# A change to a kernel

A Trainium2 kernel in raw Bass. Each change is traced through the code before it is run; then its result is given, and at the end why.

## The inputs

From the reference program:

~~~python
D_MODEL = 1024
BATCH = 1
SEQ = 512
DEPTH = 1
CHUNK = 64
POOL_WIDTH = D_MODEL // 2
POOL_GROUPS = 4
POOL_GROUP_DIM = POOL_WIDTH // POOL_GROUPS
POOL_WINDOWS = (2, 4, 8, 16)
CONV_WIDTH = D_MODEL // 2
CONV_K = 31
D_FF = 4 * D_MODEL
IN_COLS = POOL_WIDTH + 2 * CONV_WIDTH + 2 * D_MODEL
EPS = 1e-6
NSA_HEADS = 8
NSA_KV_GROUPS = 2
NSA_HPG = NSA_HEADS // NSA_KV_GROUPS
NSA_HEAD_DIM = 64
N_NSA_BRANCH = 3
CMP_LEN = 32
CMP_STRIDE = 16
CMP_HIDDEN = 128
SLC_LEN = 64
SLC_TOPK = 16
WINDOW = 512
Q_BLOCK = 128
FORCE_SCORE = 1.0e4
GLA_HEADS = 4
GLA_DK = 64
GLA_DV = 128
GLA_GATE_RANK = 16
GLA_GATE_TAU = 16.0
GLA_CHUNK = 64
ROPE_THETA = 500000.0
ROPE_DIM = NSA_HEAD_DIM // 4
D_FF_2 = (8 * D_MODEL + 3 * 256 - 1) // (3 * 256) * 256
NEG_INF = -1e30
NSA_Q_COLS = NSA_HEADS * NSA_HEAD_DIM
NSA_KV_COLS = N_NSA_BRANCH * 2 * NSA_KV_GROUPS * NSA_HEAD_DIM
NSA_GATE_COLS = NSA_HEADS * N_NSA_BRANCH
GLA_QK_COLS = GLA_HEADS * GLA_DK
GLA_V_COLS = GLA_HEADS * GLA_DV
def setup_inputs(seed=0):
    out = dict(first_inputs(seed))
    for name, value in second_inputs(seed + 1).items():
        if name != "x":
            out[name + "_2"] = value
    return out
def setup_inputs(seed=0):
    import zlib
    import numpy as np
    out = dict(_drawn_inputs(seed))
    spreads = {}
    factors = {'conv_b': 2.851,
     'conv_ln_b': 5.95,
     'norm_mix_2': 6.48,
     'cmp_pe_k_2': 8.0,
     'cmp_pe_v_2': 38.038,
     'cmp_k_w1_2': 3.97,
     'cmp_k_w2_2': 4.038,
     'gla_gate_b_2': 5.708,
     'gla_norm_2': 8.0,
     'norm_ffn_2': 17.057}
    for name, (base, spread) in spreads.items():
        noise = np.random.default_rng([zlib.crc32(name.encode()), seed]).standard_normal(out[name].shape)
        drawn = base * np.exp(spread * noise) if base else spread * noise
        out[name] = jnp.asarray(drawn.astype(out[name].dtype))
    for name, factor in factors.items():
        out[name] = (out[name] * factor).astype(out[name].dtype)
    return out
~~~

## The kernel

This version passes the check below. Parts that the changes do not touch are left out, as marked.

~~~python
import numpy as np
import concourse.bass as bass
from concourse import mybir
from contextlib import ExitStack
P = 128
T = 512
D = 1024
KT = D // P
TT = T // P
POOL_G = 4
CONV_K = 31
CONV_C = 512
CC = CONV_C // P
EPS = 1e-6
SLAB = 256
HEADS, HD = 8, 64
N_CMP = 31
GLA_H, GLA_DK, GLA_DV = 4, 64, 128
SLC_LEN, SLC_TOPK, WINDOW = 64, 16, 512
assert T <= SLC_LEN * SLC_TOPK and T <= WINDOW
LEVELS = 7
KB = 1024
C2_Q, C2_KV, C2_GATE, C2_QG, C2_KG, C2_VG, C2_LR, C2_RG, C2_MG = 0, 512, 1280, 1304, 1560, 1816, 2328, 2344, 2856
ROWS = [("norm_mix_pre", 8), ("pool_scale", 4), ("conv_b", 4), ("conv_ln_g", 4), ("conv_ln_b", 4),
# ... lines 25 to 32 left out
N_ROWS = _at
class Count:
    def __init__(self, sem):
        self.sem, self.n, self.extra = sem, 0, 0
    def inc(self, ins):
        self.n += 1
        ins.then_inc(self.sem, 1)
    def wait(self, eng, back=0):
        eng.wait_ge(self.sem, self.n - back + self.extra)
    def enter(self, i, per):
        self.extra, self.start, self.per = i * per, self.n, per
    def leave(self, times):
        assert self.n - self.start == self.per, (self.n - self.start, self.per)
        self.n, self.extra = self.start + self.per * times, 0
# ... lines 47 to 78 left out
def build(nc, a, out):
    f32, f32r, bf16 = mybir.dt.float32, mybir.dt.float32r, mybir.dt.bfloat16
    ALU, ACT, AX = mybir.AluOpType, mybir.ActivationFunctionType, mybir.AxisListType
    ADD, SUB, MUL, MAX = ALU.add, ALU.subtract, ALU.mult, ALU.max
    def at(name, shape, dt, kb):
        return nc.alloc_sbuf_tensor_at(name, [P] + shape, dt, offset=16512 + int(kb * KB))
    def f(ap):
        return ap.bitcast(f32)
    XT = at("x_T", [KT, T], f32, 0)
    HHI, HLO = at("h_hi", [KT, T], f32r, 16), at("h_lo", [KT, T], f32r, 32)
    RING = 2
    RAW = [at(f"w_raw{i}", [KT, SLAB], f32, 48 + 8 * i) for i in range(RING)]
    WHI = [at(f"w_hi{i}", [KT, SLAB], f32r, 64 + 8 * i) for i in range(RING)]
    WLO = [at(f"w_lo{i}", [KT, SLAB], f32r, 80 + 8 * i) for i in range(RING)]
    CB = 96
    IDENT = at("ident", [P], f32, CB)
    INV = {n: at(f"inv{n}", [P], f32, CB + 0.5 * (1 + j)) for j, n in enumerate((1024, 512, 128))}
    PV, CW = at("param_cols", [P], f32, CB + 2), at("conv_cols", [P], f32, CB + 2.5)
    RECIP = at("recip", [POOL_G, 16], f32, CB + 3)
    EPSB = at("eps", [1], f32, CB + 3.25)
    SEL = at("group_32nd", [TT], f32, CB + 3.25 + 1 / 32)
    TMP16 = at("pool_head", [16], f32, CB + 3.375)
    ROT = at("rot", [P], f32, CB + 3.5)
    CAUS32, CAUSB = at("causal32", [P], f32, CB + 4), at("causal", [P], bf16, CB + 4.5)
    IDENTB = at("ident_b", [P], bf16, CB + 4.75)
    CMPM32, CMPMB = at("cmp_mask32", [TT, 32], f32, CB + 5), at("cmp_mask", [TT, 32], bf16, CB + 5.5)
    ROWS_T, CROWS_T = at("param_rows", [P], f32, CB + 6), at("conv_rows", [P], f32, CB + 6.5)
    W2G = at("gla_w2", [GLA_H * GLA_DK], f32, CB + 7)
    SB = 105
    SQ = [at(f"sq{i}", [T], f32, SB + 2 * i) for i in range(2)]
    HS = [at(f"h_now{i}", [T], f32, SB + 4 + 2 * i) for i in range(2)]
    SQA, RS, RSTD = (at(n, [T], f32, SB + 8 + 2 * j) for j, n in enumerate(("sq_sum", "root", "rstd")))
    ROOTR, RSTDR = at("root_rows", [P], f32, SB + 10), at("rstd_rows", [P], f32, SB + 10.5)
    R1 = 119.5
    GT = at("gate_tanh", [2 * KT, T], f32, R1)
    XTOK = at("x_tok", [TT, D], f32, R1)
    XSQ = at("x_tok_squares", [D], f32, R1 + 16)
    DIAG = at("rstd_diagonals", [TT, P], f32, R1 + 20)
    SUM4, ROOT4 = at("x_square_sums", [TT], f32, R1 + 22), at("x_rms", [TT], f32, R1 + 22.125)
    VP = at("v_padded", [CC, 30 + T], f32, R1 + 32)
    CV = at("conv_out", [CC, T], f32, R1 + 40.5)
    PHI, PLO = at("pool_hi", [POOL_G, T], f32r, R1 + 48.5), at("pool_lo", [POOL_G, T], f32r, R1 + 56.5)
    UPRAW, UPHI, UPLO = at("up_raw", [KT, SLAB], f32, R1 + 32), at("up_hi", [KT, SLAB], f32r, R1 + 40), at("up_lo", [KT, SLAB], f32r, R1 + 48)
    CHI, CLO = at("conv_hi", [CC, T], f32r, R1 + 64.5), at("conv_lo", [CC, T], f32r, R1 + 72.5)
    PLD = at("pooled", [POOL_G, T], f32, R1 + 64.5)
    UP = [at(f"u_padded{i}", [16 + T], f32, R1 + (72.5, 84.5)[i]) for i in range(2)]
    S2 = [at(f"window_sum{i}", [16 + T], f32, R1 + 74.75 + 2.25 * i) for i in range(2)]
    POOLW = at("pool_w_sb", [POOL_G, P], f32, R1 + 82)
    SG = [at(f"glu_tanh{i}", [T], f32, SB + 4 + 2 * i) for i in range(2)]
    Y = at("y_T", [KT, T], f32, R1 + 66)
    HN = at("h_T", [KT, T], f32, R1 + 66)
    FHI = [at(f"f_hi{i}", [KT, T], f32r, R1 + 32 * i) for i in range(2)]
    FLO = [at(f"f_lo{i}", [KT, T], f32r, R1 + 16 + 32 * i) for i in range(2)]
    RL = [at(f"relu{i}", [T], f32, SB + 4 + 2 * i) for i in range(2)]
    FF = [at(f"f_now{i}", [T], f32, SB + 2 * i) for i in range(2)]
    G = [nc.alloc_psum_tensor(f"gemm{i}", [P, T], f32) for i in range(4)]
    M = [nc.alloc_psum_tensor(f"misc{i}", [P, T], f32) for i in range(4)]
    ctx = ExitStack()
    sems = {}
    def S(name):
        if name not in sems:
            sems[name] = ctx.enter_context(nc.semaphore(name))
        return sems[name]
    raw_ready = [S(f"raw_ready{i}") for i in range(RING)]
    evac = [S(f"evacuated{i}") for i in range(4)]
    PH, s_at, b_at = {}, 0, 0
# ... lines 145 to 149 left out
        PH[name] = (s_at, n, b_at, bps)
        s_at, b_at = s_at + n, b_at + n * bps
    N_SLABS = s_at
    BLOCKS_BEFORE = []
    for s0, n, b0, bps in PH.values():
        BLOCKS_BEFORE += [b0 + j * bps for j in range(n)]
    BLOCKS_BEFORE.append(b_at)
    PIECES = [4 if PH["nsa"][0] + 3 <= s < PH["nsa"][0] + 5 else 2 for s in range(N_SLABS)]
    def raw_full(s):
        return raw_ready[s % RING], 16 * sum(PIECES[s % RING:s + 1:RING])
    def wide(t):
        return t[:].rearrange("p k c -> p (k c)").rearrange("p (k c) -> p k c", c=2 * SLAB)
    def evac_at(m, i=0, per=0):
        return evac[m % 4], m // 4 + 2 + i * (per // 4)
    SECOND_UP = PH["up0"][0] + 1
    def raw_of(s):
        return UPRAW if s == SECOND_UP else RAW[s % RING]
    def hi_of(s):
        return UPHI if s == SECOND_UP else WHI[s % RING]
    def lo_of(s):
        return UPLO if s == SECOND_UP else WLO[s % RING]
    def part(t, s):
        if s == PH["small"][0]:
            return t[:, :, 0:P]
        return t[:, 0:6, :] if s >= PH["fdown2"][0] else t[:]
    def col(name, j=0, h=False):
        return PV[:, ROW0[name] + j:ROW0[name] + j + 1]
    def tiles(ap):
        return ap.rearrange("(k p) c -> p k c", p=P)
# ... lines 179 to 182 left out
    CONST_DMAS = 5
    ONEB, GTH, GATES = at("one", [1], f32, CB + 8), at("gate_tanh_small", [TT, 24], f32, CB + 8.125), at("gates", [TT, 24], f32, CB + 8.5)
    EL = at("gla_chunk_decay", [2, TT], f32, CB + 8.875)
    W1 = [at(f"cmp_w1_{i}", [16, P], f32, R1 + 8 * i) for i in range(2)]
    A = at("gla_attn", [GLA_H, T], f32, R1 + 16)
    OSB = at("gla_out", [GLA_H, T], f32, R1 + 16)
    RG = at("gla_gate", [GLA_H, T], f32, R1 + 24)
    QG, KG = at("q_gla", [2, T], f32, R1 + 32), at("k_gla", [2, T], f32, R1 + 36)
    VG = at("v_gla", [TT, GLA_H, GLA_DV], f32, R1 + 40)
    CUM, SMALL = at("log_decay", [2, T], f32, R1 + 48), at("lr_and_gates", [T], f32, R1 + 52)
    LEVM = at("level_masks", [LEVELS + 1, P], mybir.dt.uint8, R1 + 54)
    LEV32 = at("level_masks32", [LEVELS + 1, P], f32, R1 + 55)
    QL, KL = at("q_level", [2, T], f32, R1 + 55), at("k_level", [2, T], f32, R1 + 59)
    RESET = at("chunk_start", [T], f32, R1 + 59)
    RS4 = at("gla_roots", [T], f32, R1 + 55)
    ONE32 = at("one_32nd", [P], f32, CB + 6.5)
    ST = at("gla_state", [2, 3, GLA_DV], f32, R1 + 63)
    KTOK = at("k_tokens", [TT, GLA_H * GLA_DK], f32, SB + 4)
    VS = [at(f"v_stage{i}", [T], f32, SB + 10 + 2 * i) for i in range(2)]
    QR, QT = at("q_raw", [4, T], f32, R1 + 66), at("q_rope", [4, T], f32, R1 + 32)
    KR, VT = at("k_rope", [2, T], f32, R1 + 74), at("v_tokens", [2, TT, P], f32, R1 + 78)
    RAWC = at("kv_cmp_raw", [2, T], f32, R1 + 82)
    COS, SIN = at("cos", [T], f32, SB + 8), at("sin", [T], f32, R1 + 86)
    OBHI, OBLO = at("ob_hi", [4, T], f32r, R1 + 40), at("ob_lo", [4, T], f32r, R1 + 48)
    Z = at("cmp_windows", [4, T + 32], f32, R1 + 56)
    OA = at("oa_tokens", [TT, HEADS * HD], f32, R1 + 56)
    VBD = at("v_cmp_blocks", [2, 4 * HD], f32, R1 + 82)
    W2 = [at(f"cmp_w2_{i}", [HD], f32, CB + 6 + 0.25 * i) for i in range(2)]
    HX = [at(f"cmp_hidden{i}", [2 * 32], f32, R1 + 64.5 + 0.25 * i) for i in range(2)]
    HT = [at(f"cmp_tanh{i}", [2 * 32], f32, R1 + 65 + 0.25 * i) for i in range(2)]
    HB = at("cmp_bias", [2], f32, R1 + 65.5)
    KC = at("k_cmp", [32], f32, R1 + 65.625)
    KNOW = at("k_now", [T], f32, R1 + 84)
    PC, PCT = at("p_cmp", [TT, HEADS, 32], f32, SB), at("p_cmp_T", [2 * TT, P], f32, SB + 4)
    PB = [at(f"probs{i}", [2, T], f32, SB + 4 * i) for i in range(2)]
    PT = [at(f"probs_T{i}", [T], f32, SB + 8 + 2 * i) for i in range(2)]
    OTMP = at("o_scaled", [T], f32, SB + 12)
    MXC, SMC, FC = (at(n, [TT * HEADS], f32, R1 + 86 + 0.125 * j) for j, n in enumerate(("cmp_max", "cmp_sum", "cmp_factor")))
    NM = [at(f"row_max{i}", [2], f32, R1 + 86.5 + 0.0625 * i) for i in range(2)]
    NG = [at(f"neg_max{i}", [2], f32, R1 + 86.625 + 0.0625 * i) for i in range(2)]
    SUM = [at(f"row_sum{i}", [HEADS], f32, R1 + 86.75 + 0.0625 * i) for i in range(2)]
    FS = at("o_factor", [HEADS], f32, R1 + 86.875)
    OAHI, OALO = at("oa_hi", [4, T], f32r, R1 + 66), at("oa_lo", [4, T], f32r, R1 + 32)
    FG = [at(f"ffn_now{i}", [T], f32, R1 + 82 + 2 * i) for i in range(2)]
    OTK = at("out_tokens", [TT, D], f32, R1)
    XG = at("x_gained", [KT, T], f32, 16)
    ROOT_TOK, RSTD_TOK = at("out_root", [TT], f32, SB + 12), at("out_rstd", [TT], f32, SB + 12.5)
    OUT_BANKS = M[0:3] + [G[(PH["fdown2"][2] + k) % 4] for k in (7, 4, 5, 6)] + M[0:1]
    read = [S(f"misc_read{i}") for i in range(4)]
    DVE_TILES, ACT_TILES = (0, 2, 4, 6, 7), (1, 3, 5)
    H2, F2 = 7 * KT, 4 * KT
    @block.sync
    def _(sp):
        for t in range(TT):
            sp.dma_start(XTOK[:, t, :], a["x"][0, t * P:(t + 1) * P, :]).then_inc(S(f"x_loaded{t}"), 16)
        def load(s, pieces):
            assert len(pieces) == PIECES[s]
            if s >= RING:
                sp.wait_ge(S("lo_done"), s - 1)
            if s == SECOND_UP:
                sp.wait_ge(S("block_full"), PH["wo"][2])
            for dst, src in pieces:
                sp.dma_start(dst, src).then_inc(raw_ready[s % RING], 16)
        def halves(s, w, k0, c0, kts=KT):
            h, raw = kts // 2, raw_of(s)
            return [(raw[:, 0:h, :], w[:, k0:k0 + h, c0:c0 + SLAB]),
                    (raw[:, h:kts, :], w[:, k0 + h:k0 + kts, c0:c0 + SLAB])]
        def run(name, w, k0=0, c0=0, kts=KT):
            s0, n = PH[name][0:2]
            for j in range(n):
                load(s0 + j, halves(s0 + j, w, k0, c0 + SLAB * j, kts))
# ... lines 254 to 272 left out
        s0 = PH["small"][0]
# ... lines 274 to 287 left out
        s0 = PH["branch2"][0]
# ... lines 289 to 294 left out
        def gate_up(name, c0):
            s0, n = PH[name][0:2]
            for i in range(n // 2):
                for j, w in enumerate((w_g, w_u)):
                    load(s0 + j + 2 * i, halves(s0 + j + 2 * i, w, 0, c0 + SLAB * i))
# ... lines 300 to 305 left out
        for k in range(KT):
            if k in DVE_TILES:
                sp.wait_ge(S("out_ready"), DVE_TILES.index(k) + 1)
            else:
                sp.wait_ge(S("odd_out_ready"), ACT_TILES.index(k) + 1)
            sp.dma_start(out[0].rearrange("(t p) c -> p t c", p=P)[:, :, k * P:(k + 1) * P],
                         OTK[:, :, k * P:(k + 1) * P]).then_inc(S("stored"), 16)
        sp.wait_ge(S("stored"), 16 * KT)
    @block.tensor
    def _(pe):
        squares = Count(S("sq_used"))
        def gemm(s, m, kts, col0, hi, lo, ready=None):
            pe.wait_ge(evac[m % 4], m // 4 + 1)
            bank, first = G[m % 4], True
            for n, kt in enumerate(kts):
                if ready:
                    ready(n)
                for w, x in ((WHI, hi), (WHI, lo), (WLO, hi)):
                    last = n == len(kts) - 1 and w is WLO
                    mm = nc.tensor.matmul(bank[:], w[s % RING][:, kt, col0:col0 + P], x(n), start=first, stop=last)
                    first = False
            mm.then_inc(S("block_full"), 1)
        def slab(s, hi, lo, kts=range(KT), ready=None):
            pe.wait_ge(S("lo_done"), s + 1)
            for b in range(2):
                gemm(s, BLOCKS_BEFORE[s] + b, kts, P * b, hi, lo, ready if b == 0 else None)
        def h(t):
            return lambda n: t[:, n, :]
        def h_ready(base):
            return lambda n: pe.wait_ge(S("hlo_ready"), base + n + 1)
        def first_slab(s, blocks, hi_base, lo_base):
            par, m = s % RING, BLOCKS_BEFORE[s]
            pe.wait_ge(S("lo_done"), s + 1)
            for b in range(blocks):
                pe.wait_ge(evac[(m + b) % 4], (m + b) // 4 + 1)
# ... lines 341 to 346 left out
            for b in range(blocks):
                for k in range(KT):
                    pe.wait_ge(S("hlo_ready"), lo_base + k + 1)
                    mm = nc.tensor.matmul(G[(m + b) % 4][:], WHI[par][:, k, P * b:P * b + P], HLO[:, k, :],
                                          start=False, stop=k == KT - 1)
                mm.then_inc(S("block_full"), 1)
        def run(name, hi, lo, kts=range(KT), ready=None, lo_slab=0, slabs=None, new_h=None):
            s0, n, _, _ = PH[name]
            n = slabs or n
            for s in range(s0 + lo_slab, s0 + lo_slab + n):
                if new_h and s == s0 + lo_slab:
                    first_slab(s, 2, *new_h)
                else:
                    slab(s, hi, lo, kts, ready)
        def mean_rows(src, start, stop):
            for j in range(TT):
                mm = nc.tensor.matmul(M[0][32 * j:32 * j + 32, 0:P], INV[1024][:, 0:32], src[:, j * P:(j + 1) * P], start=start, stop=stop)
            return mm
        def spread_rstd(bank, n):
            pe.wait_ge(S("rows_inverted"), n)
            for j in range(TT):
                mm = nc.tensor.matmul(bank[:, j * P:(j + 1) * P], SEL[:, j:j + 1].broadcast_to([P, P]), RSTDR[:], start=True, stop=True)
            mm.then_inc(S("rstd_spread"), 1)
        def mean_of_tiles(width, count, bank, ready_sem, base, done_sem, src=None):
            for k in range(count):
                if ready_sem:
                    pe.wait_ge(ready_sem, base + k + 1)
                x = src[:, k, :] if src is not None else SQ[k % 2][:]
                mm = nc.tensor.matmul(bank[:], INV[width][:], x, start=k == 0, stop=k == count - 1)
                if k < count - 1:
                    squares.inc(mm)
            mm.then_inc(done_sem, 1)
        def mean_of_sum(n, last):
            pe.wait_ge(S("sq_added"), KT * (n + 1))
            nc.tensor.matmul(M[0][:], INV[1024][:], SQA[:], start=True, stop=False)
            pe.wait_ge(*last)
            nc.tensor.matmul(M[0][:], INV[1024][:], SQ[1][:], start=False, stop=True).then_inc(S("mean_ready"), 1)
# ... lines 384 to 397 left out
        nc.tensor.matmul(M[0][:], INV[D][:], DIAG[:].rearrange("p t n -> p (t n)"), start=True, stop=True).then_inc(S("mean_ready"), 1)
# ... lines 399 to 405 left out
        def half_depth(name, j, hi, lo):
            s0, _, b0, _ = PH[name]
            pe.wait_ge(S("lo_done"), s0 + j + 1)
            for b in range(4):
                m = b0 + 4 * j + b
                pe.wait_ge(evac[m % 4], m // 4 + 1)
                for k in range(4):
                    for n, (w, x) in enumerate(((WHI, hi), (WHI, lo), (WLO, hi))):
                        mm = nc.tensor.matmul(G[m % 4][:], wide(w[(s0 + j) % RING])[:, k, P * b:P * b + P], x[:, k, :],
                                              start=k == 0 and n == 0, stop=k == 3 and n == 2)
                mm.then_inc(S("block_full"), 1)
        pe.wait_ge(S("pool_lo_ready"), POOL_G)
        pe.wait_ge(S("conv_done"), CC)
# ... lines 419 to 429 left out
        pe.wait_ge(S("wo_squared"), KT)
        mean_rows(SQ[1][:], False, True).then_inc(S("mean_ready"), 1)
        spread_rstd(M[1], 1)
        hlo += KT
        def first_up():
            s, m = PH["up0"][0], PH["up0"][2]
            pe.wait_ge(S("lo_done"), s + 2)
            for b in range(4):
                pe.wait_ge(evac[(m + b) % 4], (m + b) // 4 + 1)
            for k in range(KT):
                pe.wait_ge(S("hhi_ready"), 2 * KT + k + 1)
                for b in range(4):
                    for w in (hi_of, lo_of):
                        nc.tensor.matmul(G[(m + b) % 4][:], w(s + b // 2)[:, k, P * (b % 2):P * (b % 2) + P], HHI[:, k, :],
                                         start=k == 0 and w is hi_of, stop=False)
                for e in {0: (), 6: (5, 6, 7), 7: ()}.get(k, (k - 1,)):
                    pe.wait_ge(S("x1_squared"), e + 1)
                    mm = mean_rows(Y[:, e, :], e == 0, e == KT - 1)
                    if e == KT - 1:
                        mm.then_inc(S("mean_ready"), 1)
            spread_rstd(M[2], 2)
            for b in range(4):
                for k in range(KT):
                    pe.wait_ge(S("hlo_ready"), hlo + k + 1)
                    mm = nc.tensor.matmul(G[(m + b) % 4][:], hi_of(s + b // 2)[:, k, P * (b % 2):P * (b % 2) + P], HLO[:, k, :],
                                          start=False, stop=k == KT - 1)
                mm.then_inc(S("block_full"), 1)
        first_up()
        run("up0", h(HHI), h(HLO), lo_slab=2, slabs=2)
# ... lines 459 to 468 left out
        def take(b):
            if misc[b].n or misc[b].extra:
                misc[b].wait(pe)
            misc[b].n += 1
            return M[b]
        hlo = H2
        s0, _, m0, _ = PH["small"]
        def plain(j):
            s = s0 + j
            slab(s, h(HHI), h(HLO))
# ... lines 479 to 488 left out
        plain(3)
        def to_tokens(src, bank, sem):
            for t in range(TT):
                mm = nc.tensor.transpose(bank[:, t * P:(t + 1) * P], src[:, t * P:(t + 1) * P], IDENT[:])
            mm.then_inc(S(sem), 1)
        def v_head(hd):
            pe.wait_ge(*evac_at(BLOCKS_BEFORE[s0 + 3] + hd))
            to_tokens(VS[hd % 2], take(hd), "v_T")
# ... lines 497 to 517 left out
        def half(j, b):
            s = s0 + j
            m = BLOCKS_BEFORE[s] + b
            if b == 0:
                pe.wait_ge(S("lo_done"), s + 1)
            gemm(s, m, range(KT), P * b, h(HHI), h(HLO))
        def v_branch(i):
            pe.wait_ge(*evac_at(BLOCKS_BEFORE[s0 + 7] + 3 + 2 * i))
            to_tokens(VS[i], take(0), "vb_T")
        def gate_block(x):
            half(12 + x // 2, x % 2)
# ... lines 529 to 597 left out
        bank = take(0)
# ... lines 599 to 602 left out
        bank = take(1)
# ... lines 604 to 649 left out
        def scores(step, g):
            t, q = step // 4, step % 4
            bank, w = take(g), t * P
            qs = QT[64 * g:64 * g + 64, q, w:w + P]
            nc.tensor.matmul(bank[:, w:w + P], IDENTB[:], CAUSB[:], start=True, stop=False)
            if t:
                nc.tensor.matmul(bank[:, 0:w], qs, KNOW[64 * g:64 * g + 64, 0:w], start=False, stop=False)
            nc.tensor.matmul(bank[:, w:w + P], qs, KNOW[64 * g:64 * g + 64, w:w + P], start=False, stop=True).then_inc(S("scores_full"), 1)
        def transpose_probs(step, g):
            t, q = step // 4, step % 4
            misc[g].wait(pe)
            bank = take(2)
            for kb in range(t + 1):
                mm = nc.tensor.transpose(bank[:, kb * P:(kb + 1) * P], PB[q % 2][:, g, kb * P:(kb + 1) * P], IDENT[:])
            mm.then_inc(S("probs_T_full"), 1)
        def values(i, step, g):
            t, q = step // 4, step % 4
            hd = 4 * g + q
            for kb in range(t + 1):
                mm = nc.tensor.matmul(M[3][:, hd * HD:(hd + 1) * HD], PT[g][:, kb * P:(kb + 1) * P],
                                      VT[:, i, kb, g * 64:g * 64 + 64], start=kb == 0, stop=kb == t)
            mm.then_inc(S("pv_done"), 1)
# ... lines 672 to 698 left out
        s0, _, b0, _ = PH["branch2"]
# ... lines 700 to 715 left out
        def out_tile(k):
            pe.wait_ge(S("x_gained"), k + 1)
            for t in range(TT):
                mm = nc.tensor.transpose(OUT_BANKS[k][:, t * P:(t + 1) * P], XG[:, k, t * P:(t + 1) * P], IDENT[:])
            mm.then_inc(S("out_T"), 1)
# ... lines 721 to 727 left out
        for t in range(TT):
            mm = nc.tensor.matmul(M[3][:, t:t + 1], SQ[1][:, t * P:(t + 1) * P], INV[1024][:, 0:1], start=False, stop=t == TT - 1)
        mm.then_inc(S("mean_ready"), 1)
        out_tile(2)
        pe.wait_ge(*evac_at(b0 + KT - 1))
# ... lines 733 to 737 left out
    def _(act):
        for dst, src in [(IDENT[:], a["c_ident"]), (ROWS_T[0:N_ROWS, :], a["rows"]),
                         (CROWS_T[0:CONV_K * CC, :], a["conv_w"][0].rearrange("k (c p) -> (k c) p", p=P))]:
            act.dma_start(dst, src).then_inc(S("rows_loaded"), 16)
        for dst, src in [(RECIP[:], a["c_recip"].rearrange("p (g n) -> p g n", n=16)),
                         (ROT[:], a["c_rot"]), (CAUS32[:], a["c_causal"]),
                         (CMPM32[:], a["c_cmp_mask"].rearrange("p (t n) -> p t n", n=32)),
                         (W2G[0:16, :], a["gla_gate_w2_2"][0])]:
            act.dma_start(dst, src).then_inc(S("consts_loaded"), 16)
        act.dma_start(POOLW[:], a["pool_w"][0].rearrange("g c d -> c g d")).then_inc(S("pool_w_loaded"), 16)
        root = Count(S("root_ready"))
        def split_hi(s):
            if s < N_SLABS:
                act.wait_ge(*raw_full(s))
                if s >= RING:
                    act.wait_ge(S("block_full"), BLOCKS_BEFORE[s - 1])
                nc.scalar.activation(part(hi_of(s), s), part(raw_of(s), s), ACT.Copy).then_inc(S("hi_done"), 1)
        def full(m, i=0, per=0):
            act.wait_ge(S("block_full"), m + 1 + i * per)
        def squares(used, x_base):
            for k in range(KT):
                act.wait_ge(S("x_ready"), x_base + k + 1)
                if k >= 2:
                    act.wait_ge(S("sq_used"), used + k - 1)
                nc.scalar.activation(SQ[k % 2][:], XT[:, k, :], ACT.Square).then_inc(S("sq_ready"), 1)
        def take_root(bank, sem, value):
            act.wait_ge(sem, value)
            root.inc(nc.scalar.activation(RS[:], bank[:], ACT.Sqrt, bias=EPSB[:]))
        def h_hi(base):
            for k in range(KT):
                act.wait_ge(S("hs_ready"), base + k + 1)
                nc.scalar.activation(HHI[:, k, :], HN[:, k, :], ACT.Copy).then_inc(S("hhi_ready"), 1)
        def run(name, evacuate, lo_slab=0, slabs=None):
            s0, n, b0, bps = PH[name]
            n = slabs or n
            s0, b0 = s0 + lo_slab, b0 + lo_slab * bps
            for i in range(n // 2):
                for j in range(2):
                    if s0 + 2 * i + j + 1 != SECOND_UP:
                        split_hi(s0 + 2 * i + j + 1)
                    for b in range(bps):
                        evacuate(bps * j + b, b0 + bps * j + b, i)
        act.wait_ge(S("eps_ready"), 1)
        for t in range(TT):
            act.wait_ge(S(f"x_loaded{t}"), 16)
# ... lines 783 to 787 left out
        for k in range(4):
            act.wait_ge(S("x_transposed"), k + 1)
            nc.scalar.activation(XT[:, k, :], G[k][:], ACT.Copy).then_inc(evac[k], 1)
        split_hi(0)
        h_hi(0)
        def merge_gate(j, m, i):
            full(m, i, 4)
            nc.scalar.activation(GT[:, j + (m - j - 12) + 4 * i, :], G[m % 4][:], ACT.Tanh, scale=0.5).then_inc(evac[m % 4], 1)
# ... lines 796 to 802 left out
        for j in range(2):
            split_hi(CC + j + 1)
            for b in range(2):
# ... lines 806 to 809 left out
                elif g == 0:
                    act.wait_ge(S("pads_ready"), 3)
                nc.scalar.activation(UP[g % 2][:, 16:16 + T], G[m % 4][:], ACT.Copy).then_inc(evac[m % 4], 1)
        run("in", merge_gate, lo_slab=6, slabs=4)
        def last_gates(s):
            for m in (2 * s, 2 * s + 1):
                full(m)
                nc.scalar.activation(GT[:, m - 12, :], G[m % 4][:], ACT.Tanh, scale=0.5).then_inc(evac[m % 4], 1)
# ... lines 818 to 821 left out
        for g in range(POOL_G):
            act.wait_ge(S("mixed"), g + 1)
            nc.scalar.activation(PHI[:, g, :], M[g][:], ACT.Copy, scale=col("pool_scale", g)).then_inc(S("pool_hi_ready"), 1)
        split_hi(13)
        last_gates(12)
# ... lines 827 to 834 left out
        for c in range(CC):
# ... lines 836 to 839 left out
            if c >= 1:
                act.wait_ge(S("silu_ready"), c)
                nc.scalar.activation(CHI[:, c - 1, :], CV[:, c - 1, :], ACT.Copy, scale=0.5).then_inc(S("chi_ready"), 1)
        act.wait_ge(S("silu_ready"), CC)
        nc.scalar.activation(CHI[:, CC - 1, :], CV[:, CC - 1, :], ACT.Copy, scale=0.5).then_inc(S("chi_ready"), 1)
        split_hi(17)
        for k in range(KT):
            act.wait_ge(S("merged_ready"), k + 1)
            nc.scalar.activation(HHI[:, k, :], HS[k % 2][:], ACT.Copy, scale=0.5).then_inc(S("hhi_ready"), 1)
            if k == 3:
                split_hi(18)
        s0, _, b0, _ = PH["wo"]
        for k in range(KT):
            m = b0 + k
            if k % 2 == 0:
                split_hi(s0 + k // 2 + 1)
            if k == KT - 1:
                split_hi(SECOND_UP)
                nc.scalar.activation(TMP16[:, 0:1], EPSB[:], ACT.Sqrt)
            full(m)
            act.wait_ge(S("sq_added"), max(k, 1))
            nc.scalar.activation(SQ[k % 2][:], G[m % 4][:], ACT.Square).then_inc(S("wo_squared"), 1)
            nc.scalar.activation(Y[:, k, :], G[m % 4][:], ACT.Copy).then_inc(evac[m % 4], 1)
        def root_of_rows(n):
            act.wait_ge(S("mean_ready"), n)
            nc.scalar.activation(ROOTR[:], M[0][:, 0:P], ACT.Sqrt, bias=EPSB[:]).then_inc(S("rows_rooted"), 1)
        root_of_rows(2)
        for k in range(KT):
            act.wait_ge(S("x_ready"), k + 1)
            nc.scalar.activation(HHI[:, k, :], XT[:, k, :], ACT.Copy, scale=col("norm_mlp_pre", k)).then_inc(S("hhi_ready"), 1)
            nc.scalar.activation(Y[:, k, :], XT[:, k, :], ACT.Square).then_inc(S("x1_squared"), 1)
        root_of_rows(3)
        act.wait_ge(S("rstd_spread"), 2)
        nc.scalar.activation(RSTD[:], M[2][:], ACT.Copy).then_inc(S("mlp_rstd"), 1)
        def up_evac(ch):
            def evacuate(j, m, i):
                r = ch * KT + j + 4 * i
                act.wait_ge(*evac_at(m, i, 4))
                act.wait_ge(S("hlo_ready"), 3 * KT + r - 1)
                nc.scalar.activation(FF[j % 2][:], RL[j % 2][:], ACT.Square)
                nc.scalar.activation(FHI[ch % 2][:, j + 4 * i, :], RL[j % 2][:], ACT.Square).then_inc(S("fhi_ready"), 1)
            return evacuate
        def nothing(j, m, i):
            pass
        def first_copy(j, m, i):
            full(m, i, 4)
            nc.scalar.activation(Y[:, j + 4 * i, :], G[m % 4][:], ACT.Copy).then_inc(evac[m % 4], 1)
        def last_square(base):
            def evacuate(j, m, i):
                act.wait_ge(*evac_at(m, i, 4))
                act.wait_ge(S("sq_added"), base + max(j, 1) + 4 * i)
                nc.scalar.activation(SQ[j % 2][:], Y[:, j + 4 * i, :], ACT.Square).then_inc(S("ysq_ready"), 1)
            return evacuate
# ... lines 893 to 904 left out
        s0, _, m0, _ = PH["small"]
        A_, same = nc.scalar.activation, Count(S("scalar_step"))
        def split(j):
            split_hi(s0 + j)
        def copy_out(m, dst, func=ACT.Copy, **kw):
            full(m)
            A_(dst, G[m % 4][:], func, **kw).then_inc(evac[m % 4], 1)
# ... lines 912 to 935 left out
        def v_out(hd):
            act.wait_ge(S("v_T"), hd + 1)
            A_(VG[:, :, hd, :], M[hd][:].rearrange("p (c d) -> p c d", d=P), ACT.Copy).then_inc(read[hd], 1)
# ... lines 939 to 943 left out
        def r_out(hd):
            full(m0 + 9 + hd)
            A_(RG[:, hd, :], G[(m0 + 9 + hd) % 4][:], ACT.Tanh, scale=0.5).then_inc(S("r_tanh"), 1)
# ... lines 947 to 953 left out
        def level(l):
            for j in range(2):
                act.wait_ge(S("dd_ready"), 2 * l + j + 1)
                same.inc(A_(HS[j][:], HS[j][:], ACT.Abs))
                same.wait(act)
                if l:
                    act.wait_ge(S("ql_ready"), 2 * l - 1 + j)
                    act.wait_ge(S("kl_ready"), 2 * l - 1 + j)
                A_(SQ[j][:], HS[j][:], ACT.Exp, scale=-1.0 / 16).then_inc(S("decay_ready"), 1)
# ... lines 963 to 987 left out
        def q_out(k):
            copy_out(mk + k, dests[k], scale=HD ** -0.5)
        def gate_out(x):
            m = BLOCKS_BEFORE[s0 + 12] + x
            copy_out(m, GT[:, KT + x, :], ACT.Tanh, scale=0.5)
# ... lines 993 to 1041 left out
            def a_out(bl):
                m = mM + bl
                full(m, i, 4)
                A_(GT[:, bl + 4 * i, :], G[m % 4][:], ACT.Tanh, scale=0.5).then_inc(evac[m % 4], 1)
# ... lines 1046 to 1063 left out
        s0 = PH["branch2"][0]
# ... lines 1065 to 1069 left out
        def x_square(base):
            def evacuate(j, m, i):
                act.wait_ge(*evac_at(m, i, 4))
                act.wait_ge(S("sq_added"), base + max(j, 1) + 4 * i)
                A_(SQ[j % 2][:], XT[:, j + 4 * i, :], ACT.Square).then_inc(S("ysq_ready"), 1)
            return evacuate
# ... lines 1076 to 1096 left out
        s0, _, b0, _ = PH["fdown2"]
        last = x_square(3 * KT)
        for k in range(KT):
# ... lines 1100 to 1104 left out
            if k < KT - 1:
                A_(XG[:, k, :], XT[:, k, :], ACT.Copy, scale=col("norm_final_2", k)).then_inc(S("x_gained"), 1)
        act.wait_ge(S("mean_ready"), 7)
        A_(ROOT_TOK[:], M[3][:, 0:TT], ACT.Sqrt, bias=EPSB[:]).then_inc(S("out_rooted"), 1)
        act.wait_ge(S("out_inverted"), 1)
# ... lines 1110 to 1115 left out
    def _(dve):
        V = nc.vector
# ... lines 1118 to 1123 left out
                V.memset(SEL[32 * q:32 * q + 32, j:j + 1], 1.0 / 32 if q == j else 0.0)
        rstd = Count(S("rstd_ready"))
        step = Count(S("vector_step"))
        def split_lo(s):
            if s < N_SLABS:
                dve.wait_ge(S("hi_done"), s + 1)
                V.tensor_tensor(part(lo_of(s), s), part(raw_of(s), s), f(part(hi_of(s), s)), SUB).then_inc(S("lo_done"), 1)
        def full(m, i=0, per=0):
            dve.wait_ge(S("block_full"), m + 1 + i * per)
        def invert(root_at, used=None):
            dve.wait_ge(S("root_ready"), root_at)
            if used:
                dve.wait_ge(*used)
            rstd.inc(V.reciprocal(RSTD[:], RS[:]))
            rstd.wait(dve)
        def h_lo(base, gain, hi_base=None):
            hi_base = base if hi_base is None else hi_base
            for k in range(KT):
                V.scalar_tensor_tensor(HN[:, k, :], XT[:, k, :], col(gain, k), RSTD[:], MUL, MUL).then_inc(S("hs_ready"), 1)
            for k in range(KT):
                dve.wait_ge(S("hhi_ready"), hi_base + k + 1)
                V.tensor_tensor(HLO[:, k, :], HN[:, k, :], f(HHI[:, k, :]), SUB).then_inc(S("hlo_ready"), 1)
        def residual(gain):
            for k in range(KT):
                V.scalar_tensor_tensor(Y[:, k, :], Y[:, k, :], col(gain, k), RSTD[:], MUL, MUL).then_inc(S("y_scaled"), 1)
                if k:
                    dve.wait_ge(S("y_scaled"), scaled[0] + k)
                    V.tensor_tensor(XT[:, k - 1, :], XT[:, k - 1, :], Y[:, k - 1, :], ADD).then_inc(S("x_ready"), 1)
            dve.wait_ge(S("y_scaled"), scaled[0] + KT)
            V.tensor_tensor(XT[:, KT - 1, :], XT[:, KT - 1, :], Y[:, KT - 1, :], ADD).then_inc(S("x_ready"), 1)
            scaled[0] += KT
        scaled = [0]
        def run(name, evacuate, lo_slab=0, slabs=None):
            s0, n, b0, bps = PH[name]
            n = slabs or n
            s0, b0 = s0 + lo_slab, b0 + lo_slab * bps
            for i in range(n // 2):
                for j in range(2):
                    if s0 + j + 1 + 2 * i != SECOND_UP:
                        split_lo(s0 + j + 1 + 2 * i)
                    for b in range(bps):
                        evacuate(bps * j + b, b0 + bps * j + b, i)
        dve.wait_ge(S("rows_transposed"), 2)
        V.tensor_copy(PV[:, 0:N_ROWS], M[1][:, 0:N_ROWS]).then_inc(S("cols_ready"), 1)
        V.tensor_scalar(CW[:, 0:CONV_K * CC], M[2][:, 0:CONV_K * CC], 0.5, None, MUL).then_inc(S("cols_ready"), 1)
# ... lines 1169 to 1177 left out
        split_lo(0)
        dve.wait_ge(S("mean_ready"), 1)
        rstd.inc(V.tensor_copy(RSTD[:], M[0][:]))
        rstd.wait(dve)
# ... lines 1182 to 1211 left out
        def glu(c):
            m = 2 * c
            dve.wait_ge(*evac_at(m + 1))
            V.scalar_tensor_tensor(VP[:, c, 30:30 + T], SG[c % 2][:], 1.0, G[m % 4][:], ADD, MUL).then_inc(evac[m % 4], 1)
        def pooled(g):
            dve.wait_ge(S("window_summed"), g + 1)
            total, u, w = S2[g % 2], UP[g % 2], 2 << g
            V.scalar_tensor_tensor(PLD[:, g, 16:T], total[:, 32:16 + T], 1.0 / w, u[:, 32:16 + T], MUL, SUB)
            if g:
                dve.wait_ge(S("pooled_ready"), g)
            step.inc(V.tensor_tensor(TMP16[:], total[:, 16:32], RECIP[:, g, :], MUL))
            step.wait(dve)
            V.tensor_tensor(PLD[:, g, 0:16], TMP16[:], u[:, 16:32], SUB).then_inc(S("pooled_ready"), 1)
# ... lines 1225 to 1264 left out
        def gated(name, k, side):
            m = PH[name][2] + k
            full(m)
            gt = GT[:, k + KT * side, :]
            V.scalar_tensor_tensor(gt, gt, 1.0, G[m % 4][:], ADD, MUL).then_inc(evac[m % 4], 1)
# ... lines 1270 to 1281 left out
        for c in range(CC):
            dve.wait_ge(S("ln_tanh"), c + 1)
            V.scalar_tensor_tensor(CV[:, c, :], SQ[c % 2][:], 1.0, CV[:, c, :], ADD, MUL).then_inc(S("silu_ready"), 1)
            if c:
                dve.wait_ge(S("chi_ready"), c)
                V.scalar_tensor_tensor(CLO[:, c - 1, :], CV[:, c - 1, :], 0.5, f(CHI[:, c - 1, :]), MUL, SUB).then_inc(S("clo_ready"), 1)
            if c % 2:
                gated("pool_out", 5 + c // 2, 0)
        dve.wait_ge(S("chi_ready"), CC)
        V.scalar_tensor_tensor(CLO[:, CC - 1, :], CV[:, CC - 1, :], 0.5, f(CHI[:, CC - 1, :]), MUL, SUB).then_inc(S("clo_ready"), 1)
        gated("pool_out", 7, 0)
        split_lo(17)
        def merged_lo(k):
            dve.wait_ge(S("hhi_ready"), KT + k + 1)
            V.scalar_tensor_tensor(HLO[:, k, :], HS[k % 2][:], 0.5, f(HHI[:, k, :]), MUL, SUB).then_inc(S("hlo_ready"), 1)
        for k in range(KT):
            gated("conv_out", k, 1)
# ... lines 1299 to 1303 left out
        def merge(name, hi_base, scale):
            s0, n, b0, bps = PH[name]
            for i in range(n // 2):
                for j in range(2):
# ... lines 1308 to 1315 left out
                    for q in range(2):
                        k = 2 * j + q
                        dve.wait_ge(S("hhi_ready"), hi_base + k + 1 + 4 * i)
                        V.scalar_tensor_tensor(HLO[:, k + 4 * i, :], HS[k % 2][:], scale, f(HHI[:, k + 4 * i, :]), MUL, SUB).then_inc(S("hlo_ready"), 1)
        def nothing(j, m, i):
            pass
        run("wo", nothing)
        split_lo(SECOND_UP)
        def invert_rows(n):
            dve.wait_ge(S("rows_rooted"), n)
            V.reciprocal(RSTDR[:], ROOTR[:]).then_inc(S("rows_inverted"), 1)
        invert_rows(1)
        dve.wait_ge(S("rstd_spread"), 1)
        mw = PH["wo"][2]
# ... lines 1330 to 1337 left out
        for k in range(KT):
            dve.wait_ge(S("hhi_ready"), 2 * KT + k + 1)
            V.scalar_tensor_tensor(HLO[:, k, :], XT[:, k, :], col("norm_mlp_pre", k), f(HHI[:, k, :]), MUL, SUB).then_inc(S("hlo_ready"), 1)
        scaled[0] += KT
        invert_rows(2)
        dve.wait_ge(S("mlp_rstd"), 1)
        def up_evac(ch):
            def evacuate(j, m, i):
                r = ch * KT + j + 4 * i
                full(m, i, 4)
                V.scalar_tensor_tensor(RL[j % 2][:], G[m % 4][:], 0.0, RSTD[:], MAX, MUL).then_inc(evac[m % 4], 1)
                dve.wait_ge(S("fhi_ready"), r + 1)
                V.tensor_tensor(FLO[ch % 2][:, j + 4 * i, :], FF[j % 2][:], f(FHI[ch % 2][:, j + 4 * i, :]), SUB).then_inc(S("hlo_ready"), 1)
            return evacuate
        def add_block(j, m, i):
            full(m, i, 4)
            y = Y[:, j + 4 * i, :]
            V.tensor_tensor(y, y, G[m % 4][:], ADD).then_inc(evac[m % 4], 1)
# ... lines 1356 to 1368 left out
        s0, _, m0, _ = PH["small"]
        def split(j):
            split_lo(s0 + j)
        def chunks(ap, n=P):
            return ap.rearrange("p (c n) -> p c n", n=n)
# ... lines 1374 to 1389 left out
        def r_gate(hd):
            m = m0 + 9 + hd
            dve.wait_ge(S("r_tanh"), hd + 1)
            V.scalar_tensor_tensor(RG[:, hd, :], RG[:, hd, :], 1.0, G[m % 4][:], ADD, MUL).then_inc(evac[m % 4], 1)
# ... lines 1394 to 1398 left out
        def distance(l):
            n = P >> l if l < LEVELS else P
            at_ = n // 2 - 1 if l < LEVELS else P - 1
            for j in range(2):
                dve.wait_ge(S("cum_ready"), 2)
                if l:
                    dve.wait_ge(S("decay_ready"), 2 * l - 1 + j)
                c = chunks(CUM[:, j, :], n)
                V.tensor_tensor(chunks(HS[j][:], n), c, c[:, :, at_:at_ + 1].broadcast_to([P, T // n, n]), SUB).then_inc(S("dd_ready"), 1)
        def decayed_q(l):
            for j in range(2):
                dve.wait_ge(S("decay_ready"), 2 * l + j + 1)
                if l:
                    dve.wait_ge(S("level_full"), 4 * l)
                V.tensor_tensor(QL[:, j, :], QG[:, j, :], SQ[j][:], MUL).then_inc(S("ql_ready"), 1)
        def pick(l):
            for hd in range(GLA_H):
                dve.wait_ge(S("level_full"), 4 * l + hd + 1)
                V.copy_predicated(chunks(A[:, hd, :]), LEVM[:, l:l + 1, :].broadcast_to([P, TT, P]), chunks(M[hd][:])).then_inc(read[hd], 1)
# ... lines 1418 to 1518 left out
            def row_max(s, g):
                q = s % 4
                dve.wait_ge(S("scores_full"), 2 * s + g + 1 + 32 * i)
                step.inc(V.reduce_max(NM[q % 2][:, g:g + 1], M[g][:, 0:(s // 4 + 1) * P], AX.X))
                step.wait(dve)
                V.tensor_scalar(NG[q % 2][:, g:g + 1], NM[q % 2][:, g:g + 1], -1.0, None, MUL).then_inc(S("neg_ready"), 1)
# ... lines 1525 to 1547 left out
        def add_to_x(j, m, i):
            full(m, i, 4)
            x = XT[:, j + 4 * i, :]
            V.tensor_tensor(x, x, G[m % 4][:], ADD).then_inc(evac[m % 4], 1)
# ... lines 1552 to 1580 left out
        s0, _, b0, _ = PH["fdown2"]
# ... lines 1582 to 1597 left out
    def _(pool):
        Q = nc.gpsimd
# ... lines 1600 to 1622 left out
        def merge_sum(name, base, lo_base):
            s0, n, b0, bps = PH[name]
            for i in range(n // 2):
                for k in range(4):
                    m = b0 + 2 * k + 1
                    pool.wait_ge(*evac_at(m, i, 8))
                    pool.wait_ge(*evac_at(m - 1, i, 8))
                    pool.wait_ge(S("hlo_ready"), lo_base + k - 1 + 4 * i)
                    Q.tensor_tensor(HS[k % 2][:], GT[:, k + 4 * i, :], GT[:, KT + k + 4 * i, :], ADD).then_inc(S("merged_ready"), 1)
# ... lines 1632 to 1637 left out
        def add_squares(n, mean_at, ready):
            pool.wait_ge(S("mean_ready"), mean_at)
            Q.memset(SQA[:], 0.0).then_inc(S("sq_added"), 1)
            for j in range(KT - 1):
                pool.wait_ge(*ready(j))
                pool.wait_ge(S("sq_added"), KT * n + 1 + j)
                Q.tensor_tensor(SQA[:], SQA[:], SQ[j % 2][:], ADD).then_inc(S("sq_added"), 1)
# ... lines 1645 to 1659 left out
        def decayed_k(l, at_):
            for j in range(2):
                pool.wait_ge(S("decay_ready"), at_ + j + 1)
                if l:
                    pool.wait_ge(S("level_full"), 4 * l)
                Q.tensor_tensor(KL[:, j, :], KG[:, j, :], SQ[j][:], MUL).then_inc(S("kl_ready"), 1)
# ... lines 1666 to 1692 left out
                    Q.tensor_tensor(WLO[s % RING][:], RAW[s % RING][:], f(WHI[s % RING][:]), SUB).then_inc(S("lo_done"), 1)
# ... lines 1694 to 1699 left out
_CONSTS = constants()
_OUT = (1, T, D)
def kernel(**inputs):
# ... lines 1703 to 1710 left out
    for name, v in arrays.items():
        aps[name] = nc.dram_tensor(f"in_{name}", v.shape, _mybir.dt.from_np(v.dtype), kind="ExternalInput").ap()
    out = nc.dram_tensor("out", _OUT, _mybir.dt.float32, kind="ExternalOutput").ap()
# ... lines 1714 to 1717 left out
~~~

## The check

Each version is built for the chip and then run in the instruction-level simulator with its race detector on. The run must end, and the outputs must be finite and agree with the reference within bounds. A version can fail by a data race, a semaphore race, a deadlock, NaN or inf, wrong values, a read of memory that it has not written, or a refusal by the build. The simulator fills memory that was never written with NaN and refuses most reads of bytes that still belong to an earlier tile.

## Change 1, to the kernel above

~~~diff
--- before.py
+++ after.py
@@ -118,7 +118,9 @@
     VP = at("v_padded", [CC, 30 + T], f32, R1 + 32)
     CV = at("conv_out", [CC, T], f32, R1 + 40.5)
     PHI, PLO = at("pool_hi", [POOL_G, T], f32r, R1 + 48.5), at("pool_lo", [POOL_G, T], f32r, R1 + 56.5)
-    UPRAW, UPHI, UPLO = at("up_raw", [KT, SLAB], f32, R1 + 32), at("up_hi", [KT, SLAB], f32r, R1 + 40), at("up_lo", [KT, SLAB], f32r, R1 + 48)
+    UPRAW = [at(f"up_raw{i}", [KT, SLAB], f32, R1 + 32 + 16 * i) for i in range(2)]
+    UPLO = [at(f"up_lo{i}", [KT, SLAB], f32r, R1 + 32 + 16 * i) for i in range(2)]
+    UPHI = [at(f"up_hi{i}", [KT, SLAB], f32r, R1 + 40 + 16 * i) for i in range(2)]
     CHI, CLO = at("conv_hi", [CC, T], f32r, R1 + 64.5), at("conv_lo", [CC, T], f32r, R1 + 72.5)
     PLD = at("pooled", [POOL_G, T], f32, R1 + 64.5)
     UP = [at(f"u_padded{i}", [16 + T], f32, R1 + (72.5, 84.5)[i]) for i in range(2)]
@@ -156,18 +158,20 @@
     BLOCKS_BEFORE.append(b_at)
     PIECES = [4 if PH["nsa"][0] + 3 <= s < PH["nsa"][0] + 5 else 2 for s in range(N_SLABS)]
     def raw_full(s):
-        return raw_ready[s % RING], 16 * sum(PIECES[s % RING:s + 1:RING])
+        if s in EARLY:
+            return S(f"up_raw_ready{EARLY[s]}"), 32
+        return raw_ready[s % RING], 16 * sum(PIECES[x] for x in range(s % RING, s + 1, RING) if x not in EARLY)
     def wide(t):
         return t[:].rearrange("p k c -> p (k c)").rearrange("p (k c) -> p k c", c=2 * SLAB)
     def evac_at(m, i=0, per=0):
         return evac[m % 4], m // 4 + 2 + i * (per // 4)
-    SECOND_UP = PH["up0"][0] + 1
+    EARLY = {PH["up0"][0] + 1: 0, PH["up0"][0] + 2: 1}
     def raw_of(s):
-        return UPRAW if s == SECOND_UP else RAW[s % RING]
+        return UPRAW[EARLY[s]] if s in EARLY else RAW[s % RING]
     def hi_of(s):
-        return UPHI if s == SECOND_UP else WHI[s % RING]
+        return UPHI[EARLY[s]] if s in EARLY else WHI[s % RING]
     def lo_of(s):
-        return UPLO if s == SECOND_UP else WLO[s % RING]
+        return UPLO[EARLY[s]] if s in EARLY else WLO[s % RING]
     def part(t, s):
         if s == PH["small"][0]:
             return t[:, :, 0:P]
@@ -237,10 +241,13 @@
             sp.dma_start(XTOK[:, t, :], a["x"][0, t * P:(t + 1) * P, :]).then_inc(S(f"x_loaded{t}"), 16)
         def load(s, pieces):
             assert len(pieces) == PIECES[s]
+            if s in EARLY:
+                sp.wait_ge(S("block_full"), PH["wo"][2])
+                for dst, src in pieces:
+                    sp.dma_start(dst, src).then_inc(S(f"up_raw_ready{EARLY[s]}"), 16)
+                return
             if s >= RING:
                 sp.wait_ge(S("lo_done"), s - 1)
-            if s == SECOND_UP:
-                sp.wait_ge(S("block_full"), PH["wo"][2])
             for dst, src in pieces:
                 sp.dma_start(dst, src).then_inc(raw_ready[s % RING], 16)
         def halves(s, w, k0, c0, kts=KT):
@@ -320,9 +327,9 @@
             for n, kt in enumerate(kts):
                 if ready:
                     ready(n)
-                for w, x in ((WHI, hi), (WHI, lo), (WLO, hi)):
-                    last = n == len(kts) - 1 and w is WLO
-                    mm = nc.tensor.matmul(bank[:], w[s % RING][:, kt, col0:col0 + P], x(n), start=first, stop=last)
+                for w, x in ((hi_of, hi), (hi_of, lo), (lo_of, hi)):
+                    last = n == len(kts) - 1 and w is lo_of
+                    mm = nc.tensor.matmul(bank[:], w(s)[:, kt, col0:col0 + P], x(n), start=first, stop=last)
                     first = False
             mm.then_inc(S("block_full"), 1)
         def slab(s, hi, lo, kts=range(KT), ready=None):
@@ -442,13 +449,13 @@
                     for w in (hi_of, lo_of):
                         nc.tensor.matmul(G[(m + b) % 4][:], w(s + b // 2)[:, k, P * (b % 2):P * (b % 2) + P], HHI[:, k, :],
                                          start=k == 0 and w is hi_of, stop=False)
-                for e in {0: (), 6: (5, 6, 7), 7: ()}.get(k, (k - 1,)):
-                    pe.wait_ge(S("x1_squared"), e + 1)
-                    mm = mean_rows(Y[:, e, :], e == 0, e == KT - 1)
-                    if e == KT - 1:
-                        mm.then_inc(S("mean_ready"), 1)
-            spread_rstd(M[2], 2)
+            for k in range(KT):
+                pe.wait_ge(S("x1_squared"), k + 1)
+                mm = mean_rows(Y[:, k, :], k == 0, k == KT - 1)
+            mm.then_inc(S("mean_ready"), 1)
             for b in range(4):
+                if b == 1:
+                    spread_rstd(M[2], 2)
                 for k in range(KT):
                     pe.wait_ge(S("hlo_ready"), hlo + k + 1)
                     mm = nc.tensor.matmul(G[(m + b) % 4][:], hi_of(s + b // 2)[:, k, P * (b % 2):P * (b % 2) + P], HLO[:, k, :],
@@ -749,7 +756,7 @@
         def split_hi(s):
             if s < N_SLABS:
                 act.wait_ge(*raw_full(s))
-                if s >= RING:
+                if s >= RING and s not in EARLY:
                     act.wait_ge(S("block_full"), BLOCKS_BEFORE[s - 1])
                 nc.scalar.activation(part(hi_of(s), s), part(raw_of(s), s), ACT.Copy).then_inc(S("hi_done"), 1)
         def full(m, i=0, per=0):
@@ -773,7 +780,7 @@
             s0, b0 = s0 + lo_slab, b0 + lo_slab * bps
             for i in range(n // 2):
                 for j in range(2):
-                    if s0 + 2 * i + j + 1 != SECOND_UP:
+                    if s0 + 2 * i + j + 1 not in EARLY:
                         split_hi(s0 + 2 * i + j + 1)
                     for b in range(bps):
                         evacuate(bps * j + b, b0 + bps * j + b, i)
@@ -853,8 +860,10 @@
             m = b0 + k
             if k % 2 == 0:
                 split_hi(s0 + k // 2 + 1)
+            if k == KT - 2:
+                split_hi(s0 + 5)
+                split_hi(s0 + 6)
             if k == KT - 1:
-                split_hi(SECOND_UP)
                 nc.scalar.activation(TMP16[:, 0:1], EPSB[:], ACT.Sqrt)
             full(m)
             act.wait_ge(S("sq_added"), max(k, 1))
@@ -1159,7 +1168,7 @@
             s0, b0 = s0 + lo_slab, b0 + lo_slab * bps
             for i in range(n // 2):
                 for j in range(2):
-                    if s0 + j + 1 + 2 * i != SECOND_UP:
+                    if s0 + j + 1 + 2 * i not in EARLY:
                         split_lo(s0 + j + 1 + 2 * i)
                     for b in range(bps):
                         evacuate(bps * j + b, b0 + bps * j + b, i)
@@ -1320,7 +1329,8 @@
         def nothing(j, m, i):
             pass
         run("wo", nothing)
-        split_lo(SECOND_UP)
+        for s in EARLY:
+            split_lo(s)
         def invert_rows(n):
             dve.wait_ge(S("rows_rooted"), n)
             V.reciprocal(RSTDR[:], ROOTR[:]).then_inc(S("rows_inverted"), 1)
~~~

### Trace

**Step 1. The diff in order.**
- Allocation: UPRAW, UPLO and UPHI become pairs. Raw and lo share R1+32..40 (i=0) and R1+48..56 (i=1). Hi sits at R1+40..48 and R1+56..64.
- `raw_full`: early slabs get the semaphores `up_raw_ready0/1` at 32, and other slabs leave them out of the sum.
- `EARLY` replaces `SECOND_UP`, and `raw_of/hi_of/lo_of` index it.
- `load`: early slabs wait only for `block_full`.
- `gemm`: weights come through `hi_of(s)` and `lo_of(s)`.
- `first_up`: the mean matmuls (M[0]) follow the HHI loop, and `spread_rstd(M[2], 2)` moves to b == 1.
- `split_hi`: no `block_full` wait for early slabs.
- Both `run` helpers skip early slabs.
- ACT in wo splits `s0 + 5` and `s0 + 6` at k = 6. DVE splits both after `run("wo", nothing)`.

**Step 2. Slab numbers.** IN_COLS = 3584 gives 14 slabs, 0 to 13. The printed `split_hi(17)`, then `split_hi(18)` before wo's `split_hi(s0 + k // 2 + 1)`, put wo at s0 = 18. Its 8 blocks are 4 slabs, 18 to 21, and up0 starts at 22. So EARLY = {23: 0, 24: 1}, and `s0 + 5`, `s0 + 6` are 23 and 24. The PH table is left out, but these calls agree with it.

**Step 3. Are the counting semaphores still in slab order?** ACT in wo: k = 0 gives 19, k = 2 gives 20, k = 4 gives 21, k = 6 gives 22, 23, 24. DVE's `run("wo")` does 19, 20, 21, 22, then 23 and 24. For up0, a helper run from slab 22 asks for 23 (skipped), 24 (skipped), 25, 26. The calling lines are left out; the old skip of `SECOND_UP` inside the helper shows that the run covers slab 22's iteration. Each slab increments `hi_done` and `lo_done` once, in order.

**Step 4. Raw semaphores.** For slab 25, `range(1, 26, 2)` without 23 counts exactly the loads that raised `raw_ready[1]`. For slab 26, `range(0, 27, 2)` without 24 matches `raw_ready[0]`. Each early slab has two pieces from `halves`, 2 × 16 = 32, on a semaphore of its own. Could slab 26's increments satisfy slab 22's wait? Load 26 waits for `lo_done` ≥ 25, which follows `hi_done` 25, and ACT issued that after its wait for slab 22. Load 25 waits for `lo_done` ≥ 24, likewise after slab 21's wait. No mixed increments.

**Step 5. Is R1+32..64 free when the early DMAs start?** Former owners are VP (32 to about 40.5), CV (40.5 to 48.5), PHI (48.5 to 56.5) and PLO (56.5 to 64.5). The newly claimed part is R1+56..64, so the tail of PHI and most of PLO. PE waits `pool_lo_ready` ≥ POOL_G and `conv_done` ≥ CC before the output projections, whose matmuls read PHI and PLO. `sp.wait_ge(S("block_full"), PH["wo"][2])` means every block before wo has completed, and matmuls complete in program order as the Trainium skill's TensorE page says. CV's last reader is the CLO write, which conv_out consumes. Load 22, earlier on SP, also waited for `lo_done` ≥ 21, which follows all of DVE's merge work. The dropped `lo_done` wait guarded RAW ring slots, and the early slabs use none. GT ends at R1+32 and Y starts at R1+66, so neither neighbour is touched.

**Step 6. Can the lo write destroy raw while ACT still reads it?** UPLO[i] lies exactly on UPRAW[i]. DVE waits `hi_done` ≥ s + 1, raised when ACT's copy completes. The subtraction then reads raw and hi and writes raw's own address, element for element. The Trainium skill's VectorE page warns of overlap in 2-port modes; `tensor_tensor` has no such mode, and the overlap is exact rather than shifted. The two-source operands start at partition 0. The f32 input, f32r output and SBUF placement match the former subtraction.

**Step 7. The removed `block_full` wait in `split_hi`.** It protected a weight buffer still being multiplied. UPHI[0] and UPHI[1] had no earlier slab. Their former owners are ordered through the load's `block_full` wait, the DMA, and `act.wait_ge(*raw_full(s))`. That closes both writes.

**Step 8. Ring reuse afterwards.** Slab 25 writes WHI[1], last held by 21. Its wait is BLOCKS_BEFORE[24], past slab 23. Slab 26 writes WHI[0], last held by 22, after BLOCKS_BEFORE[25]. RAW[1] and RAW[0] were last used by 21 and 22, both covered by the `lo_done` waits.

**Step 9. Who reads slab 24's weights?** `run("up0", ..., lo_slab=2, slabs=2)` calls `slab(24)`, which waits `lo_done` ≥ 25, then `gemm` reads UPHI[1] and UPLO[1] through `hi_of/lo_of`. The comparison `w is lo_of` marks the last product, so stop falls on the same matmul as before. `first_up` waits `lo_done` ≥ 24, covering 22 and 23. `half_depth` keeps WHI/WLO, but it serves projections before wo.

**Step 10. When is R1+32..64 overwritten?** FHI[1] and FLO[1] take exactly 32..64. Their writes belong to `up_evac(1)`, after `block_full` of an up1 block. PE finishes slab 24's matmuls earlier in its program order. up0's evacuation writes FHI[0] and FLO[0], R1..32.

**Step 11. Could moving the splits to k = 6 stall?** `split_hi(22)` needs blocks through slab 20, `block_full` ≥ b0 + 6; ACT has evacuated k = 0 to 5 by then. Loads 23 and 24 themselves wait only for `block_full` ≥ b0; load 22, ahead of them on SP, waits for `lo_done` ≥ 21, and slab 20's hi half was issued at k = 2. PE's slab 21 needs `lo_done` 22, whose hi half was issued at k = 4. So PE does not need the stalled ACT instructions in order to let the DMAs finish.

**Step 12. The mean in `first_up`.** PE's HHI loop waits `hhi_ready` up to 2·KT + 8. ACT produces HHI and the squares without waiting for PE's mean. Then k = 0 writes M[0] with start for each of the four 32-partition outputs, k = 3 accumulates, and k = 7 stops and raises `mean_ready` to 3. ACT's earlier read of M[0], `root_of_rows(2)`, precedes `x1_squared` ≥ 1. `mm` there is the last returned matmul. The sum and its order over e are unchanged.

**Step 13. Is there a cycle around the moved spread?** PE b = 0 waits for `hlo_ready` hlo + 1..8; DVE produces all eight before `invert_rows(2)`. That wants `rows_rooted` 2, from `root_of_rows(3)`, from `mean_ready` 3, already issued. PE at b = 1 then sees `rows_inverted` 2. RSTDR is rewritten only after DVE's wait on `rstd_spread` ≥ 1. Block 0 may be full earlier, but DVE evacuates it only after `mlp_rstd`, and G and M[2] are separate banks. Accumulations left open in the other G banks are undisturbed by start in M[2].

**Step 14. Weighing.** Nothing printed is left open. The riskiest new access is the in-place UPLO write over UPRAW together with slab 24's weights at R1+56..64. `dve.wait_ge(S("hi_done"), s + 1)` closes the first, and `block_full` ≥ PH["wo"][2] closes the second. The remaining doubt lies in the left-out run calls for up0. The forecast is a pass.

Verdict before the run: it passes the check (chance of passing: 88 in 100).

### Result

The version passed the check. It also gave the right result on a Trainium2 chip.

## Why change 1 passed

A near version failed with a data race:

~~~text
RaceCondition: Single-core race (core 0)
WRITE(w_hi1_55) without proper synchronization with prior op READ(w_hi1_55) which is DVE instruction #259, but this WRITE is only synchronized with DVE instructions through #258.
Prior Instruction I-10106 : DVE TensorTensor wait:S[hi_done]>=22 out=[dt.float32r@w_lo1_57_set:[[2048, 128], [1, 2048]]] in=[dt.float32@w_raw1_53_set:[[2048, 128], [1, 2048]], dt.float32@w_hi1_55_set:[[2048, 128], [1, 2048]]] op=AluOpType.subtract  update:S[lo_done]++1
[cut]
~~~

From that version to this one:

~~~diff
--- before.py
+++ after.py
@@ -759,5 +759,5 @@
                 if s >= RING and s not in EARLY:
                     act.wait_ge(S("block_full"), BLOCKS_BEFORE[s - 1])
-                nc.scalar.activation(part(WHI[s % RING], s), part(RAW[s % RING], s), ACT.Copy).then_inc(S("hi_done"), 1)
+                nc.scalar.activation(part(hi_of(s), s), part(raw_of(s), s), ACT.Copy).then_inc(S("hi_done"), 1)
         def full(m, i=0, per=0):
             act.wait_ge(S("block_full"), m + 1 + i * per)
@@ -1137,5 +1137,5 @@
             if s < N_SLABS:
                 dve.wait_ge(S("hi_done"), s + 1)
-                V.tensor_tensor(part(WLO[s % RING], s), part(RAW[s % RING], s), f(part(WHI[s % RING], s)), SUB).then_inc(S("lo_done"), 1)
+                V.tensor_tensor(part(lo_of(s), s), part(raw_of(s), s), f(part(hi_of(s), s)), SUB).then_inc(S("lo_done"), 1)
         def full(m, i=0, per=0):
             dve.wait_ge(S("block_full"), m + 1 + i * per)
~~~

The riskiest edit is `if s >= RING and s not in EARLY:`, which drops ACT's wait on `block_full` for slabs 23 and 24. In a ring buffer that wait keeps a new slab's hi write behind earlier users of the same slot: the matmuls, and through `lo_done` the DVE subtraction. Dropping it is sound only because `hi_of(s)` and `raw_of(s)` send these slabs to `UPHI[EARLY[s]]` and `UPRAW[EARLY[s]]`. Those bytes' former users are ordered by the load's `sp.wait_ge(S("block_full"), PH["wo"][2])`, then by `raw_full`.

The near version dropped the wait but still wrote `part(WHI[s % RING], s)`. Slab 21 and slab 23 are both 1 modulo 2. I-10106 waits `hi_done`>=22, so it is slab 21's subtraction, reading `w_hi1_55`. The message says the later write is synchronized only through DVE #258, while that read is #259. The writer is not named; likely it is slab 23's ACT copy. The DVE line had to move as well, so that it subtracts the pair that was loaded and writes the buffer the matmuls read through `lo_of`.

The kernel before the change had both protections: UPHI for its single early slab, and the `block_full` wait. The rule, that a reused buffer needs an ordering with its last reader, comes from the message and the code.

The trace in hindsight. The forecast was right. Steps 7 and 8 decided it: step 7 says "UPHI[0] and UPHI[1] had no earlier slab", and step 8 shows that ring slots are rewritten only after their waits. The recount agrees: wo starts at 18, slabs 23 and 24 are early, and `BLOCKS_BEFORE[21]` is b0 + 6. Steps 2, 3 and 10 lean on left-out PH and `run` lines, and step 9's remark on where `half_depth` is used leans on left-out calls. The pass settles the stated doubt about the up0 calls for this build, and the chip run gave the right result.

To carry over. When a change drops a buffer-reuse wait for selected slabs, check that every load, write and read of those slabs names the separate buffers, and that the load itself waits for the last users of those bytes.
